# A change to a kernel

A Trainium2 kernel in Tile. Each change is traced through the code before it is run; then its result is given, and at the end why.

## The inputs

From the reference program:

~~~python
D_MODEL = 1024
BATCH = 1
SEQ = 512
DEPTH = 2
D_MIX = D_MODEL
D_S5 = D_MIX // 2
S5_GROUP = 16
S5_GROUPS = D_S5 // S5_GROUP
S5_STATE = 64
DT_MIN = 0.001
DT_MAX = 0.1
D_GLA = D_MIX - D_S5
GLA_HEADS = 4
GLA_DV = D_GLA // GLA_HEADS
GLA_DK = GLA_DV // 2
GLA_KDIM = GLA_HEADS * GLA_DK
GLA_GATE_RANK = 16
GLA_GATE_NORM = 16.0
GLA_CHUNK = 64
D_IN = D_S5 + 2 * GLA_KDIM + 2 * D_GLA + GLA_GATE_RANK
D_FF = 256 * (-(-(8 * D_MODEL) // (3 * 256)))
EPS = 1e-6
kernel_name = "hymba_s5_gla_hybrid_trunk"
_drawn_inputs = setup_inputs
def setup_inputs(seed: int = 0) -> dict:
    key = jax.random.key(seed)
    ks = jax.random.split(key, 22)
    n_idx = jnp.arange(S5_STATE, dtype=jnp.float32)
    lam_im = jnp.broadcast_to(jnp.pi * n_idx, (DEPTH, S5_GROUPS, S5_STATE))
    return {
        'x': _normal(ks[0], (BATCH, SEQ, D_MODEL), 1.0),
        'norm_mix': 1.0 + _normal(ks[1], (DEPTH, D_MODEL), 0.02),
        'w_in': _normal(ks[2], (DEPTH, D_MODEL, D_IN), D_MODEL ** -0.5),
        's5_lam_re': -0.5 + _normal(ks[3], (DEPTH, S5_GROUPS, S5_STATE), 0.01),
        's5_lam_im': lam_im + _normal(ks[4], (DEPTH, S5_GROUPS, S5_STATE), 0.01),
        's5_b_re': _normal(ks[5], (DEPTH, S5_GROUPS, S5_STATE, S5_GROUP), (2 * S5_GROUP) ** -0.5),
        's5_b_im': _normal(ks[6], (DEPTH, S5_GROUPS, S5_STATE, S5_GROUP), (2 * S5_GROUP) ** -0.5),
        's5_c_re': _normal(ks[7], (DEPTH, S5_GROUPS, S5_GROUP, S5_STATE), S5_STATE ** -0.5),
        's5_c_im': _normal(ks[8], (DEPTH, S5_GROUPS, S5_GROUP, S5_STATE), S5_STATE ** -0.5),
        's5_d': _normal(ks[9], (DEPTH, D_S5), 1.0),
        's5_log_step': jax.random.uniform(ks[10], (DEPTH, S5_GROUPS), jnp.float32,
                                          minval=math.log(DT_MIN), maxval=math.log(DT_MAX)),
        's5_w_glu': _normal(ks[11], (DEPTH, D_S5, D_S5), D_S5 ** -0.5),
        's5_b_glu': _normal(ks[12], (DEPTH, D_S5), 0.02),
        's5_out_norm': 1.0 + _normal(ks[13], (DEPTH, D_S5), 0.02),
        'gla_w_gate': _normal(ks[14], (DEPTH, GLA_GATE_RANK, GLA_KDIM), GLA_GATE_RANK ** -0.5),
        'gla_b_gate': _normal(ks[15], (DEPTH, GLA_KDIM), 0.1),
        'gla_out_norm': 1.0 + _normal(ks[16], (DEPTH, D_GLA), 0.02),
        'w_out': _normal(ks[17], (DEPTH, D_MIX, D_MODEL), D_MIX ** -0.5),
        'norm_ffn': 1.0 + _normal(ks[18], (DEPTH, D_MODEL), 0.02),
        'w_ffn_in': _normal(ks[19], (DEPTH, D_MODEL, 2 * D_FF), D_MODEL ** -0.5),
        'w_ffn_out': _normal(ks[20], (DEPTH, D_FF, D_MODEL), D_FF ** -0.5),
        'norm_final': 1.0 + _normal(ks[21], (D_MODEL,), 0.02),
    }
def setup_inputs(seed=0):
    import zlib
    import numpy as np
    out = dict(_drawn_inputs(seed))
    spreads = {}
    factors = {'s5_lam_re': 8.0,
     's5_b_glu': 7.353,
     's5_out_norm': 3.119,
     'gla_out_norm': 5.718,
     'norm_ffn': 3.112,
     'norm_final': 2.749}
    for name, (base, spread) in spreads.items():
        noise = np.random.default_rng([zlib.crc32(name.encode()), seed]).standard_normal(out[name].shape)
        drawn = base * np.exp(spread * noise) if base else spread * noise
        out[name] = __import__('jax').numpy.asarray(drawn.astype(out[name].dtype))
    for name, factor in factors.items():
        out[name] = (out[name] * factor).astype(out[name].dtype)
    return out
~~~

## The kernel

This version passes the check below. Parts that the changes do not touch are left out, as marked.

~~~python
import math
from contextlib import ExitStack
import numpy as np
import concourse.bass as bass
import concourse.tile as tile
from concourse import mybir
from concourse._compat import with_exitstack
F32 = mybir.dt.float32
F32R = mybir.dt.float32r
U32 = mybir.dt.uint32
AF = mybir.ActivationFunctionType
ALU = mybir.AluOpType
P = 128
L = 512
DM = 1024
KD = DM // P
DEPTH = 2
D_IN = 2064
DFF = 2816
NFF = DFF // P
EPS = 1e-6
NCH = 8
TS = 4
CS = 16
NB = 4
UB = 8
FF_PARTS = (3, 4, 5, 5, 5)
O_Q, O_K, O_V, O_G, O_R = 512, 768, 1024, 1536, 2048
SMALL = {}
# ... lines 30 to 36 left out
NSMALL = _off
NHEAD = SMALL["wgate"][0]
NROT = 16 + P // 16
CONST = {}
# ... lines 41 to 44 left out
NCONST = _off
NCST = NCONST - NROT
def ff_plan():
    parts = []
    n0 = 0
    for n in FF_PARTS:
        parts.append(list(range(n0, n0 + n)))
        n0 += n
    return parts
def out_order(kk):
    order = []
    head = [(n, k) for n in range(2) for k in kk[:-1]] + [(n, kk[-1]) for n in range(2)]
    order += head
    for n in range(2, KD):
        order += [(n, k) for k in kk]
    return order
def block_order():
    order = [("in", k, n * P) for k in range(KD) for n in range(2)]
    for n in (2, 3):
        order += [("in", k, n * P) for k in range(KD)]
    for n in (0, 2, 1, 3):
        order += [("in", k, O_Q + n * P) for k in range(KD)]
    for n in range(4):
        order += [("in", k, O_G + n * P) for k in range(KD)]
    for k in range(KD):
        order += [("in", k, O_V + n * P) for n in range(4)]
    for n in range(4):
        order += [("glu", k, n * P) for k in range(4)]
    for half in range(2):
        for n in range(KD):
            order += [("out", 4 * half + k, n * P) for k in range(4)]
    parts = ff_plan()
    def ff_in(j):
        r = []
        for base in (0, DFF):
            r += [("fin", k, base + j * P) for k in range(KD)]
        return r
    for i, part in enumerate(parts):
        order += [b for j in (part if i == 0 else part[1:]) for b in ff_in(j)]
        if i + 1 < len(parts):
            order += ff_in(parts[i + 1][0])
        order += [("fout", k, n * P) for n, k in out_order(part)]
    return order
ORDER = block_order()
BIDX = {b: i for i, b in enumerate(ORDER)}
NUNIT = len(ORDER) // UB
assert NUNIT * UB == len(ORDER) and len(BIDX) == len(ORDER)
class Weights:
    LOOK = 2
    def __init__(self, tc, pool, src):
        self.tc, self.nc, self.pool, self.src = tc, tc.nc, pool, src
        self.raw, self.split = {}, {}
        self.next_raw = self.next_split = 0
    def load(self, upto):
        while self.next_raw <= min(upto, DEPTH * NUNIT - 1):
            u = self.next_raw
            t = self.pool.tile([P, UB * P], F32, tag="raw", name=f"raw{u}", bufs=2)
            self.raw[u] = t
            self.next_raw += 1
            self.nc.sync.dma_start(t, self.src[u])
    def head(self):
        raw = self.raw.pop(0)
        hi = self.pool.tile([P, UB * P], F32R, tag="whi", name="whi0", bufs=3)
        lo = self.pool.tile([P, UB * P], F32R, tag="wlo", name="wlo0", bufs=3)
        self.split[0] = (hi, lo)
        self.next_split = 1
        for a, b in ((0, 2), (2, 8)):
            s = slice(a * P, b * P)
            self.nc.scalar.copy(hi[:, s], raw[:, s])
            self.nc.vector.tensor_tensor(lo[:, s], raw[:, s], hi[:, s].bitcast(F32), op=ALU.subtract)
            yield
    def ensure(self, u):
        while self.next_split <= min(u + self.LOOK, DEPTH * NUNIT - 1):
            v = self.next_split
            self.load(v + 1)
            raw = self.raw.pop(v)
            hi = self.pool.tile([P, UB * P], F32R, tag="whi", name=f"whi{v}", bufs=3)
            lo = self.pool.tile([P, UB * P], F32R, tag="wlo", name=f"wlo{v}", bufs=3)
            self.nc.scalar.copy(hi, raw)
            with self.tc.high_priority():
                self.nc.vector.tensor_tensor(lo, raw, hi.bitcast(F32), op=ALU.subtract)
            self.split[v] = (hi, lo)
            self.next_split += 1
            self.split.pop(v - 6, None)
    def tick(self):
        if self.at % UB == UB - 1:
            self.ensure(self.at // UB + 1)
    def get(self, l, blk, width=1):
        b = BIDX[blk]
        u = l * NUNIT + b // UB
        s = (b % UB) * P
        self.ensure(u)
        self.at = l * NUNIT * UB + b + width - 1
        hi, lo = self.split[u]
        return hi[:, s:s + width * P], lo[:, s:s + width * P]
@with_exitstack
def tile_trunk(
# ... lines 142 to 151 left out
):
    nc = tc.nc
    PS = bass.MemoryType.PSUM
    cp = ctx.enter_context(tc.tile_pool(name="cp", bufs=1))
    wp = ctx.enter_context(tc.tile_pool(name="wp", bufs=1))
    ap = ctx.enter_context(tc.tile_pool(name="ap", bufs=1))
    pp = ctx.enter_context(tc.tile_pool(name="pp", bufs=1, space=PS))
    NACT = 47
    def act(name, dt=F32, shape=(P, L)):
        return ap.tile(list(shape), dt, tag="act", name=name, bufs=NACT)
    def psum(name, tag="mm"):
        return pp.tile([P, L], F32, tag=tag, name=name, bufs=4)
    W = Weights(tc, wp, wst)
    xall = cp.tile([P, NHEAD + KD * L], F32, name="xall")
    xT = [xall[:, NHEAD + k * L:NHEAD + (k + 1) * L] for k in range(KD)]
    cst = cp.tile([P, NCST], F32, name="cst")
    sml = [cp.tile([P, NSMALL], F32, name=f"sml{l}") for l in range(DEPTH)]
    lam = cp.tile([P, 3, DEPTH, 16], F32, name="lam")
    cidx_t = cp.tile([P, NROT], F32, name="cidx_t")
    ones = cp.tile([P, P], F32, name="ones")
    bias = cp.tile([P, 4], F32, name="bias")
    b_eps, b_one, b_hpi = bias[:, 0:1], bias[:, 1:2], bias[:, 2:3]
    loaded = [None]
    def table(name):
        if loaded[0] != name:
            nc.scalar.preload_act_table_set(name)
            loaded[0] = name
    GELU = "gelu_apprx_tanh_and_others"
    LNEXP, SILU = "natural_log_exp_and_others", "silu_and_others"
    def startup():
        table(LNEXP)
        raw0 = wp.tile([P, UB * P], F32, tag="raw", name="raw0", bufs=2)
        W.raw[0], W.next_raw = raw0, 1
# ... lines 185 to 208 left out
    def S(l, n):
        a, b = SMALL[n]
        if l == 0 and b <= NHEAD:
            return xall[:, a:b]
        return sml[l][:, a:b]
    Wk = cp.tile([P, 16, 2, P], F32, name="Wk")
    Vx = cp.tile([P, 16, 2, TS, 2, 16], F32, name="Vx")
    Tz = cp.tile([P, 16, P], F32, name="Tz")
    cosT = cp.tile([P, 16, P], F32, name="cosT")
    sinT = cp.tile([P, 16, P], F32, name="sinT")
    M, A, SB = ALU.mult, ALU.add, ALU.subtract
    RND = 1.5 * 2.0 ** 23
    NS = DEPTH * 16
    sp = {}
    def prep_small():
        v = nc.vector
        def st(n):
            sp[n] = cp.tile([P, NS], F32, name=f"sp_{n}")
# ... lines 227 to 252 left out
        PIF = 3.1415925
# ... lines 254 to 296 left out
    def bcast(a, shape, axis):
        return a.unsqueeze(axis).to_broadcast(list(shape))
    def spv(n, l):
        return sp[n][:, 16 * l:16 * l + 16]
    g3 = [P, 16, 16]
    def v3(t, i=0):
        return t[:, 256 * i:256 * i + 256].rearrange("p (a b) -> p a b", a=16)
    def v4(t):
        return t.rearrange("p (a b) -> p a b", a=4)
    def prep_load(l):
        bcs = []
        for i in range(2):
            t = act(f"bc{l}{i}")
            nc.sync.dma_start(t, s5bc[l][:, 2 * i:2 * i + 2].rearrange("p a b -> p (a b)"))
            bcs.append(t)
        return bcs, zeros(f"bk{l}")
    def zeros(name):
# ... lines 314 to 318 left out
        return r
    def blk4(t):
        return t.rearrange("p (a b c) -> p a b c", a=16, b=2)
    def cplx(e, l, xr, xi, yr, yi, dst_r, dst_i, conj=False):
# ... lines 323 to 328 left out
        for o, a, b in dst_r(u[0], u[1]):
            e.tensor_tensor(o, a, b, op=A if conj else SB)
        for o, a, b in dst_i(u[2], u[3]):
            if conj:
                e.tensor_tensor(o, b, a, op=SB)
            else:
                e.tensor_tensor(o, a, b, op=A)
    def halves(t):
        def f(a, b):
            return [
                (t[64 * g:64 * g + 64, :, g, :], a[64 * g:64 * g + 64], b[64 * g:64 * g + 64])
                for g in range(2)
            ]
        return f
    def prep_w(l, e, pl):
        bcs, bk = pl
        bb = act(f"bb{l}")
        bbr, bbi = v3(bb, 0), v3(bb, 1)
        cplx(e, l, v3(bcs[0], 0), v3(bcs[0], 1), spv("fr", l), spv("fi", l),
             lambda a, b: [(bbr, a, b)], lambda a, b: [(bbi, a, b)])
        for g in range(2):
            h = slice(64 * g, 64 * g + 64)
            e.tensor_copy(blk4(bk[0])[h, :, g, :], bbr[h])
            e.tensor_copy(blk4(bk[1])[h, :, g, :], bbi[h])
        yield
        def to_w(t, part, d):
            for q in range(4):
                nc.vector.transpose(
                    Wk[32 * d:32 * d + 32, :, part, 32 * q:32 * q + 32], t[32 * q:32 * q + 32]
                )
        def flat(t):
# ... lines 360 to 365 left out
        for n in (2, 3, 1):
# ... lines 367 to 369 left out
            if n > 1:
                cplx(nc.gpsimd, l, bbr, bbi, spv(f"a{n}r", l), spv(f"a{n}i", l),
                     halves(blk4(w[0])), halves(blk4(w[1])))
        to_w(bk[0], 0, 3)
        yield
        to_w(bk[1], 1, 3)
        yield
        cplx(e, l, bbr, bbi, spv("a1r", l), spv("a1i", l), halves(blk4(ws[1][0])), halves(blk4(ws[1][1])))
        yield
        for n in (1, 2, 3):
            for i in range(2):
                to_w(ws[n][i], i, 3 - n)
                yield
    def prep_v(l, e, pl):
        bcs, bk = pl
        ck = zeros(f"ck{l}")
        cr, nci = v3(bcs[1], 0), v3(bcs[1], 1)
        nc.scalar.mul(nci, nci, -1.0)
        for g in range(2):
            h = slice(64 * g, 64 * g + 64)
            nc.scalar.copy(blk4(ck[0])[h, :, g, :], cr[h])
            nc.scalar.copy(blk4(ck[1])[h, :, g, :], nci[h])
        for n in (1, 2, 3, 4):
            cplx(e, l, cr, nci, spv(f"a{n}r", l), spv(f"a{n}i", l),
                 halves(Vx[:, :, 0, n - 1]), halves(Vx[:, :, 1, n - 1]), conj=True)
            yield
        idd = act(f"idd{l}")
        nc.vector.tensor_tensor(
            idd[0:32].rearrange("p (a b) -> p a b", a=16), bcast(C("ident")[0:32, 0:32], [32, 16, 32], 1),
            bcast(S(l, "dskip")[0:32], [32, 16, 32], 2), op=M,
        )
        yield
        for b in range(NB):
            ps = psum(f"kt{l}{b}")
            for j in range(4):
                pr = 4 * b + j
                o = j * P
                for part in range(2):
                    nc.tensor.matmul(
                        ps[0:32, o:o + 32], bk[part][:, 32 * pr:32 * pr + 32],
                        ck[part][:, 32 * pr:32 * pr + 32], start=(part == 0), stop=(part == 1),
                    )
                for part in range(2):
                    nc.tensor.matmul(
                        ps[0:32, o + 32:o + P], bk[part][:, 32 * pr:32 * pr + 32],
                        Vx[:, pr, part, 0:3].rearrange("p a b c -> p (a b c)"),
                        start=(part == 0), stop=(part == 1),
                    )
            sl = slice(4 * b, 4 * b + 4)
            kv = v4(ps)
            for t in range(TS):
                h, c = slice(32 * t, 32 * t + 32), 32 * t + 32
                with tc.high_priority():
                    nc.vector.tensor_tensor(
                        Tz[h, sl, c - 32:c], kv[0:32, :, 0:32],
                        idd[0:32, P * b:P * b + P].rearrange("p (a b) -> p a b", a=4), op=A,
                    )
                if c < P:
                    nc.scalar.copy(Tz[h, sl, c:P], kv[0:32, :, 32:P - 32 * t])
            yield
    def prep_rot(l, e):
        sl = slice(16 * l, 16 * l + 16)
        sh = [P, 16, NROT]
        def v16(t):
            return t[:, 0:16 * NROT].rearrange("p (a b) -> p a b", a=16)
        cidx = bcast(cidx_t, sh, 1)
        f, k, g = act(f"rf{l}"), act(f"rk{l}"), act(f"rg{l}")
        v = nc.vector
        n = 16 * NROT
        v.tensor_tensor(v16(f), cidx, bcast(sp["rhi"][:, sl], sh, 2), op=M)
        v.tensor_scalar(k[:, 0:n], f[:, 0:n], RND, -RND, op0=A, op1=A)
        v.tensor_tensor(f[:, 0:n], f[:, 0:n], k[:, 0:n], op=SB)
        v.tensor_tensor(v16(g), cidx, bcast(sp["rlo"][:, sl], sh, 2), op=M)
        v.tensor_tensor(f[:, 0:n], f[:, 0:n], g[:, 0:n], op=A)
        v.tensor_scalar(k[:, 0:n], f[:, 0:n], RND, -RND, op0=A, op1=A)
        v.tensor_tensor(f[:, 0:n], f[:, 0:n], k[:, 0:n], op=SB)
        yield
        table(SILU)
        nc.scalar.activation(k[:, 0:n], f[:, 0:n], AF.Abs)
        nc.scalar.activation(g[:, 0:n], f[:, 0:n], AF.Sin, scale=6.283185)
        nc.scalar.activation(k[:, 0:n], k[:, 0:n], AF.Sin, scale=-6.283185, bias=b_hpi)
        yield
        for b in range(NB):
            so = slice(4 * b, 4 * b + 4)
            full = [P, 4, P // 16, 16]
            def fine(t):
                return v16(t)[:, so, 0:16].unsqueeze(2).to_broadcast(full)
            def coarse(t):
                return v16(t)[:, so, 16:NROT].unsqueeze(3).to_broadcast(full)
            def tv(t):
                return t.rearrange("p a (x y) -> p a x y", y=16)
            t = act(f"rt{l}{b}")
            tw = t.rearrange("p (a x y) -> p a x y", a=4, y=16)
            co, si = tv(cosT[:, so]), tv(sinT[:, so])
            e.tensor_tensor(co, coarse(k), fine(k), op=M)
            e.tensor_tensor(tw, coarse(g), fine(g), op=M)
            e.tensor_tensor(co, co, tw, op=SB)
            e.tensor_tensor(si, coarse(g), fine(k), op=M)
            e.tensor_tensor(tw, coarse(k), fine(g), op=M)
            e.tensor_tensor(si, si, tw, op=A)
            yield
    def mm3(ps, whi, wlo, xh, xl, start, stop):
        nc.tensor.matmul(ps, whi, xh, start=start, stop=False)
        nc.tensor.matmul(ps, whi, xl, start=False, stop=False)
        nc.tensor.matmul(ps, wlo, xh, start=False, stop=stop)
    def split(name, src, gain=None):
        hi, lo = act(name + "h", F32R), act(name + "l", F32R)
        if gain is None:
            nc.scalar.copy(hi, src)
            nc.vector.tensor_tensor(lo, src, hi.bitcast(F32), op=ALU.subtract)
        else:
            nc.scalar.activation(hi, src, AF.Copy, scale=gain)
            nc.vector.scalar_tensor_tensor(
                lo, src, gain, hi.bitcast(F32), op0=ALU.mult, op1=ALU.subtract
            )
        return hi, lo
    class SumSq:
        def __init__(self, name):
            self.acc, self.name, self.eng = None, name, nc.gpsimd
        def add(self, src, scale=1.0):
            t = act(f"sq_{self.name}")
            nc.scalar.activation(t, src, AF.Square, scale=scale)
            if self.acc is None:
                self.acc = t
            else:
                self.eng.tensor_tensor(self.acc, self.acc, t, op=ALU.add)
    def rstd_of(sq, n, name, sq2=None):
        ps = psum(f"ss_{name}", "aux")
        nc.tensor.matmul(ps, ones, sq, start=True, stop=sq2 is None)
        if sq2 is not None:
            nc.tensor.matmul(ps, ones, sq2, start=False, stop=True)
        r = act(f"rs_{name}")
        table(LNEXP)
        nc.scalar.activation(r, ps, AF.Ln, scale=1.0 / n, bias=b_eps)
        nc.scalar.activation(r, r, AF.Exp, scale=-0.5)
        return r
    class XPrep:
        def __init__(self, l, which):
            self.h, self.l, self.gain = {}, {}, S(l, which)
            self.ss = SumSq(f"x{l}{which}")
        def split(self, k):
            self.h[k], self.l[k] = split(f"x{k}", xT[k], self.gain[:, k:k + 1])
        def add(self, k):
            self.split(k)
            self.ss.add(xT[k])
    wrs, wraw = {}, {}
    def wr_load(l):
        wraw[l] = act(f"wrr{l}", F32, (P, KD, 16))
        nc.sync.dma_start(wraw[l], wr[l])
    def r_weights(l):
        raw = wraw.pop(l)
        t = wrs[l] = cp.tile([P, KD, 2, 16], F32R, tag="wrs", name=f"wrs{l}")
        nc.scalar.copy(t[:, :, 0], raw)
        nc.vector.tensor_tensor(t[:, :, 1], raw, t[:, :, 0].bitcast(F32), op=SB)
# ... lines 524 to 527 left out
    def mix(l, xp, nxt, bg):
        def dense(blkf, name):
            ps = psum(name)
            for k in range(KD):
                hi, lo = W.get(l, blkf(k))
                mm3(ps, hi, lo, xp.h[k], xp.l[k], k == 0, k == KD - 1)
            W.tick()
            flush()
            return ps
# ... lines 537 to 542 left out
        R = {}
        def norm():
# ... lines 545 to 551 left out
            rcol = R["rcol"] = cp.tile([P, 4], F32, tag="rcol", name=f"rcol{l}")
# ... lines 553 to 560 left out
        U = {}
# ... lines 562 to 567 left out
        def u_pair():
            ps = pair(lambda k: ("in", k, 0), lambda k: ("in", k, P), f"u{l}")
            r_tile()
            u_copy(0, ps[0])
            norm()
            with tc.high_priority():
                nc.vector.tensor_tensor(R["r"], R["psr"][0:32], R["rstd"][0:32], op=M)
            u_copy(1, ps[1])
            for b in range(2):
                u_scale(b)
        def u_tile(b, mid=None):
            ps = dense(lambda k: ("in", k, b * P), f"u{l}{b}")
            if mid is not None:
                mid()
            u_evac(b, ps)
# ... lines 583 to 630 left out
        def gate_b(hp):
# ... lines 632 to 637 left out
            d = dec[hp] = cp.tile([P, NCH], F32, tag=f"dec{hp}", name=f"dec{l}{hp}")
# ... lines 639 to 648 left out
        def k_tile(hp):
            ps = dense(lambda k: ("in", k, O_K + hp * P), f"k{l}{hp}")
            _, ei, ee = E[hp]
            t = act(f"k{l}{hp}")
            nc.vector.tensor_tensor(t, ps, R["rstd"], op=M)
            nc.vector.tensor_tensor(ei, t, ei, op=M)
            nc.vector.tensor_tensor(ee, t, ee, op=M)
            ki[hp], ke[hp] = ei, ee
        rot = {}
        def s5_fwd(b):
            ps = [psum(f"x{l}{b}{i}", "aux") for i in range(2)]
            for part in range(2):
                for j in range(4):
                    nc.tensor.matmul(
                        ps[part][:, j * P:(j + 1) * P], Wk[:, 4 * b + j, part], U[b][:, j],
                        start=True, stop=True,
                    )
            co = cosT[:, 4 * b:4 * b + 4].rearrange("p a b -> p (a b)")
            si = sinT[:, 4 * b:4 * b + 4].rearrange("p a b -> p (a b)")
            v = nc.vector
            a1, a2, a3, a4 = (act(f"ro{l}{b}{i}") for i in range(4))
            v.tensor_tensor(a1, ps[0], co, op=M)
            v.tensor_tensor(a4, ps[0], si, op=M)
            v.tensor_tensor(a2, ps[1], si, op=M)
            v.tensor_tensor(a3, ps[1], co, op=M)
            pe = nc.gpsimd
            pe.tensor_tensor(a1, a1, a2, op=A)
            pe.tensor_tensor(a3, a3, a4, op=SB)
            for dst, src in ((a2, a1), (a4, a3)):
                for j in range(4):
                    cs = slice(j * P, (j + 1) * P)
                    c = 16 * l + 4 * b + j
                    v.tensor_tensor_scan(
                        dst[:, cs], sp["mag4"][:, c:c + 1].to_broadcast([P, P]), src[:, cs], 0.0, M, A
                    )
            rot[b] = (a1, a2, a3, a4, co, si)
        sst5 = {}
        def s5_back(b):
            a1, a2, a3, a4, co, si = rot.pop(b)
            v = nc.vector
            b1, b2 = act(f"rp{l}{b}0"), act(f"rp{l}{b}1")
            sr, sm = act(f"sr{l}{b}"), act(f"sm{l}{b}")
            nc.gpsimd.memset(v4(sr)[:, :, 0:1], 0.0)
            nc.gpsimd.memset(v4(sm)[:, :, 0:1], 0.0)
            v.tensor_tensor(a1, a2, co, op=M)
            v.tensor_tensor(a3, a4, si, op=M)
            pe = nc.gpsimd
            pe.tensor_tensor(
                v4(sr)[:, :, 1:P], v4(a1)[:, :, 0:P - 1], v4(a3)[:, :, 0:P - 1], op=SB
            )
            v.tensor_tensor(b1, a2, si, op=M)
            v.tensor_tensor(b2, a4, co, op=M)
            pe.tensor_tensor(
                v4(sm)[:, :, 1:P], v4(b1)[:, :, 0:P - 1], v4(b2)[:, :, 0:P - 1], op=A
            )
            sst5[b] = (sr, sm)
        y, yh = {}, {}
        def s5_y(b):
            sr, sm = sst5.pop(b)
            ps = psum(f"y{l}{b}", "aux")
            for j in range(4):
                o = ps[:, j * P:(j + 1) * P]
                pr = 4 * b + j
                cs = slice(j * P, (j + 1) * P)
                nc.tensor.matmul(o, Tz[:, pr], U[b][:, j], start=True, stop=False)
                for part, s_ in ((0, sr), (1, sm)):
                    nc.tensor.matmul(
                        o, Vx[:, pr, part].rearrange("p a b c -> p (a b c)"), s_[:, cs],
                        start=False, stop=(part == 1),
                    )
            t_ = y[b] = act(f"y{l}{b}")
            table(GELU)
            yv = ntc(t_)
            for j in range(4):
                for t in range(TS):
                    nc.scalar.activation(
                        yv[32 * j:32 * j + 32, :, t, :],
                        ps[32 * t:32 * t + 32, j * P:(j + 1) * P].rearrange("p (n c) -> p n c", n=NCH),
                        AF.Gelu_apprx_tanh,
                    )
        v_sb = []
        def v_tiles(mid):
            flush()
            vps = [psum(f"v{l}{m}") for m in range(4)]
            for k in range(KD):
                hi, lo = W.get(l, ("in", k, O_V), 4)
                for m in range(4):
                    ms = slice(m * P, (m + 1) * P)
                    nc.tensor.matmul(vps[m], xp.h[k][:, ms], hi, start=(k == 0), stop=False)
                    nc.tensor.matmul(vps[m], xp.h[k][:, ms], lo, start=False, stop=False)
                    nc.tensor.matmul(vps[m], xp.l[k][:, ms], hi, start=False, stop=(k == KD - 1))
                W.tick()
                for f in mid.get(k, ()):
                    f()
            for m in range(4):
                t = act(f"v{l}{m}")
                nc.scalar.mul(t, vps[m], R["rcol"][:, m:m + 1])
                v_sb.append(t)
        keT, Sst, upds = [], [], {}
        def ke_t(hp):
            ps = psum(f"kT{l}{hp}", "aux")
            for m in range(4):
                ms = slice(m * P, (m + 1) * P)
                nc.tensor.transpose(ps[:, ms], ke[hp][:, ms], C("ident"))
            t = act(f"keT{l}{hp}")
            nc.scalar.copy(t, ps)
            keT.append(t)
        def upd_a(hp):
            sst = [act(f"sst{l}{hp}{i}", F32, (P, 4, P)) for i in range(2)]
            Sst.append(sst)
            ups = [psum(f"up{l}{hp}{par}", "aux") for par in range(2)]
            for n in range(NCH - 1):
                tk = slice(64 * (n % 2), 64 * (n % 2) + 64)
                for e in range(2):
                    nc.tensor.matmul(
                        ups[n % 2][64 * e:64 * e + 64, (n // 2) * P:(n // 2 + 1) * P],
                        keT[hp][tk, (n // 2) * P + 64 * e:(n // 2) * P + 64 * e + 64],
                        v_sb[n // 2][tk, (2 * hp + e) * P:(2 * hp + e + 1) * P],
                        start=True, stop=True,
                    )
            upds[hp] = ups
        def upd_b(hp):
            ups, sst = upds.pop(hp), Sst[hp]
            for n in range(NCH - 1):
                up = ups[n % 2][:, (n // 2) * P:(n // 2 + 1) * P]
                nxt_s = sst[(n + 1) // 4][:, (n + 1) % 4]
                if n == 0:
                    nc.vector.tensor_copy(nxt_s, up)
                else:
                    nc.vector.scalar_tensor_tensor(
                        nxt_s, sst[n // 4][:, n % 4], dec[hp][:, n:n + 1], up, op0=M, op1=A,
                    )
        scT = {}
        def score(h):
            hp, dk = h // 2, slice(64 * (h % 2), 64 * (h % 2) + 64)
            t = act(f"sc{l}{h}")
            nc.gpsimd.memset(t, 0.0)
            ps = psum(f"sc{l}{h}", "aux")
            for m in range(4):
                ms = slice(m * P, (m + 1) * P)
                nc.tensor.matmul(ps[:, ms], ki[hp][dk, ms], qd[hp][dk, ms], start=True, stop=True)
            nc.vector.copy_predicated(v4(t), bcast(C("causal"), [P, 4, P], 1).bitcast(U32), v4(ps))
            scT[h] = t
        sg = {}
        def g_tile(h):
            ps = dense(lambda k: ("in", k, O_G + h * P), f"g{l}{h}")
            g = act(f"g{l}{h}")
            nc.vector.tensor_tensor(g, ps, R["rstd"], op=M)
            t = act(f"th{l}{h}")
            if loaded[0] != SILU:
                table(GELU)
            nc.scalar.activation(t, g, AF.Tanh, scale=0.5)
            late.append(lambda: nc.vector.scalar_tensor_tensor(g, t, 1.0, g, op0=A, op1=M))
            sg[h] = g
        o_sb = {}
        def o_tile(h):
            hp, dk = h // 2, slice(64 * (h % 2), 64 * (h % 2) + 64)
            ps = psum(f"o{l}{h}")
            for m in range(4):
                ms = slice(m * P, (m + 1) * P)
                nc.tensor.matmul(
                    ps[:, ms], v_sb[m][:, h * P:(h + 1) * P], scT[h][:, ms], start=True, stop=False,
                )
                for n in (2 * m, 2 * m + 1):
                    if n == 0:
                        continue
                    ns = slice(n * 64, n * 64 + 64)
                    nc.tensor.matmul(
                        ps[:, ns], Sst[hp][n // 4][dk, n % 4], qd[hp][dk, ns],
                        start=False, stop=(n % 2 == 1),
                    )
            o, sq = act(f"o{l}{h}"), act(f"os{l}{h}")
            nc.scalar.copy(o, ps)
            nc.scalar.activation(sq, ps, AF.Square)
            o_sb[h] = (o, sq)
        hbias = cp.tile([P, 4], F32, tag="hb", name=f"hb{l}")
        hg = cp.tile([P, 8], F32, tag="hg", name=f"hg{l}")
        ss = SumSq(f"s5{l}")
        go, s5o = {}, {}
        def glu(n, *mid):
            if n == 0:
                nc.vector.tensor_scalar(hbias, S(l, "bglu"), 0.5, None, op0=M)
                nc.vector.tensor_scalar(hg[:, 0:4], S(l, "s5n"), 0.5, None, op0=M)
                nc.vector.tensor_scalar(hg[:, 4:8], S(l, "glan"), 0.5, None, op0=M)
            ps = psum(f"gl{l}{n}")
            for k in range(4):
                hi, lo = W.get(l, ("glu", k, n * P))
                mm3(ps, hi, lo, yh[k][0], yh[k][1], k == 0, k == 3)
                if k < len(mid):
                    mid[k]()
            t = act(f"gt{l}{n}")
            table(GELU)
            nc.scalar.activation(t, ps, AF.Tanh, scale=0.5, bias=hbias[:, n:n + 1])
            nc.vector.scalar_tensor_tensor(t, t, 1.0, y[n], op0=A, op1=M)
            s5o[n] = split(f"so{l}{n}", t, hg[:, n:n + 1])
            ss.add(t, 0.5)
        def gla_out(h):
            r = rstd_of(o_sb[h][1], P, f"gla{l}{h}")
            o = o_sb[h][0]
            nc.vector.tensor_tensor(o, o, r, op=M)
            nc.vector.scalar_tensor_tensor(o, o, hg[:, 4 + h:5 + h], sg[h], op0=M, op1=M)
            go[h] = split(f"go{l}{h}", o)
        def s5_norm():
            R["s5"] = rstd_of(ss.acc, 512, f"s5{l}")
        wops = {}
        def s5_evac(n, ps):
            t = act(f"wo{l}{n}")
            nc.vector.tensor_tensor(t, ps, R["s5"], op=M)
            nc.vector.tensor_tensor(xT[n], xT[n], t, op=A)
        def w_out(half, src, n):
            ps = psum(f"wo{l}{half}{n}")
            for k in range(4):
                hi, lo = W.get(l, ("out", 4 * half + k, n * P))
                mm3(ps, hi, lo, src[k][0], src[k][1], k == 0, k == 3)
            if half == 0:
                if n == 1:
                    s5_norm()
                    s5_evac(0, wops.pop(0))
                if n == 0:
                    wops[n] = ps
                else:
                    s5_evac(n, ps)
            else:
                nc.vector.tensor_tensor(xT[n], xT[n], ps, op=A)
                nxt.add(n)
        if l > 0:
            u_pair()
            u_tile(2)
            gate_a(0)
            gate_a(1)
            gate_c(0)
            gate_c(1)
            u_tile(3, lambda: (gate_b(0), gate_b(1)))
            s5_fwd(0)
            q_tile(0)
            s5_back(0)
            s5_fwd(1)
            k_tile(0)
            s5_y(0)
            q_tile(1)
            s5_back(1)
            s5_fwd(2)
            k_tile(1)
            s5_y(1)
            s5_back(2)
            s5_fwd(3)
            g_tile(0)
            ke_t(0)
            ke_t(1)
# ... lines 898 to 900 left out
            g_tile(2)
            s5_y(3)
            g_tile(3)
            v_tiles({k: [lambda h=k - 2: score(h)] for k in (2, 3, 4, 5)})
        else:
            region.enter_context(tc.manual_schedule(engines={mybir.EngineType.DVE}))
            u_pair()
            bg()
            u_tile(2)
            bg()
            gate_a(0)
            gate_a(1)
            u_tile(3, lambda: (gate_c(0), gate_c(1)))
            bg()
            q_tile(0, lambda: (gate_b(0), gate_b(1)))
            bg()
            k_tile(0)
            bg()
            q_tile(1)
            bg()
            k_tile(1)
            bg()
            g_tile(0)
            bg()
            ke_t(0)
            g_tile(1)
            ke_t(1)
            bg()
            g_tile(2)
            s5_fwd(0)
            bg()
            region.close()
            s5_back(0)
            g_tile(3)
            bg()
            s5_fwd(1)
            v_tiles({
                1: [lambda: s5_y(0), lambda: s5_back(1), lambda: s5_fwd(2)],
                4: [lambda: s5_y(1), lambda: s5_back(2), lambda: s5_fwd(3)],
                5: [lambda: score(0)],
                6: [lambda: score(1)],
                7: [lambda: s5_y(2), lambda: s5_back(3), lambda: score(2), lambda: score(3)],
            })
        for b in range(NB - 1 if l == 0 else NB):
            if b in y:
                yh[b] = split(f"yg{l}{b}", y[b])
        upd_a(0)
        upd_b(0)
        if l == 0:
            s5_y(3)
        if l == 0:
            for b in range(NB):
                if b not in yh:
                    yh[b] = split(f"yg{l}{b}", y[b])
        glu(0, lambda: upd_a(1))
        upd_b(1)
        glu(1, lambda: o_tile(0))
        glu(2, lambda: o_tile(1))
        glu(3, lambda: o_tile(2))
        o_tile(3)
        for n in range(KD):
            w_out(0, s5o, n)
            if n < 4:
                gla_out(n)
        for n in range(KD):
            w_out(1, go, n)
    def ffn(l, xp, nxt, bg):
        parts = ff_plan()
        rstd = [None]
        hs = {}
        def ff_in(j):
            pg, pu = psum(f"fg{l}{j}"), psum(f"fu{l}{j}")
            first = rstd[0] is None
            ks = [range(KD - 1), (KD - 1,)] if first else [range(KD)]
            for kk in ks:
                for base, ps in ((0, pg), (DFF, pu)):
                    for k in kk:
                        hi, lo = W.get(l, ("fin", k, base + j * P))
                        mm3(ps, hi, lo, xp.h[k], xp.l[k], k == 0, k == KD - 1)
            if first:
                rstd[0] = rstd_of(xp.ss.acc, DM, f"ffn{l}")
            g, u = act(f"fg{l}{j}"), act(f"fu{l}{j}")
            nc.vector.tensor_tensor(g, pg, rstd[0], op=M)
            table(SILU)
            nc.scalar.activation(g, g, AF.Silu)
            nc.vector.tensor_tensor(u, pu, rstd[0], op=M)
            nc.vector.tensor_tensor(u, g, u, op=M)
            hs[j] = split(f"h{l}{j}", u)
            bg()
        def ff_out(part, last):
            ps = {}
            for n, k in out_order(part):
                if n not in ps:
                    ps[n] = psum(f"fo{l}{n}")
                hi, lo = W.get(l, ("fout", k, n * P))
                mm3(ps[n], hi, lo, hs[k][0], hs[k][1], k == part[0], k == part[-1])
                if k == part[-1]:
                    nc.vector.tensor_tensor(xT[n], xT[n], ps[n], op=A)
                    if last:
                        nxt.add(n)
        for i, part in enumerate(parts):
            for j in (part if i == 0 else part[1:]):
                ff_in(j)
            if i + 1 < len(parts):
                ff_in(parts[i + 1][0])
            ff_out(part, i + 1 == len(parts))
    class Final:
        def __init__(self):
            self.ss = SumSq("fin")
            self.g = {}
        def add(self, k):
            if k < KD - 1:
                self.ss.add(xT[k])
            else:
                self.last = act("sqlast")
                nc.scalar.activation(self.last, xT[k], AF.Square)
            t = self.g[k] = act(f"fg{k}")
            nc.gpsimd.tensor_scalar(t, xT[k], S(0, "nfin")[:, k:k + 1], None, op0=M)
# ... lines 1019 to 1021 left out
    def drain(g):
        for _ in g:
            pass
    with tc.manual_schedule(engines={mybir.EngineType.PE, mybir.EngineType.Activation, mybir.EngineType.SP}):
        startup()
        xp = XPrep(0, "nmix")
# ... lines 1028 to 1031 left out
        for k in range(KD):
# ... lines 1033 to 1038 left out
            if k > 2:
                xp.ss.add(xT[k - 3])
        W.LOOK = 2
        next(small_)
        r_weights(0)
        for k in range(KD - 3, KD):
            xp.ss.add(xT[k])
        pl = prep_load(0)
        nc.sync.dma_start(cst, const[:, 0:NCST])
        drain(small_)
        next(rots)
        nc.gpsimd.memset(Vx, 0.0)
        nc.gpsimd.memset(Tz, 0.0)
        nc.sync.dma_start(sml[1], small[1])
        pw_ = prep_w(0, nc.vector, pl)
        pv_ = prep_v(0, nc.gpsimd, pl)
        for _ in range(2):
            next(pv_)
        step0 = [0]
        BG_W = (1, 1, 1, 2, 1, 1, 1, 1, 1, 1)
        def bg0():
            i = step0[0]
            step0[0] += 1
            for _ in range(BG_W[i] if i < len(BG_W) else 0):
                next(pw_, None)
            if i == 4:
                next(rots)
            if i in (2, 3, 6, 7, 8, 9, 10):
                next(pv_, None)
            if i in (5, 6, 7, 8):
                next(rots)
            if i == 10:
                drain(pv_)
        for l in range(DEPTH):
            xf = XPrep(l, "nffn")
            mix(l, xp, xf, bg0)
            if l + 1 < DEPTH:
                xp = XPrep(l + 1, "nmix")
                side = {}
                def bg1():
                    if not side:
                        wr_load(l + 1)
                        side["pl"] = prep_load(l + 1)
                        return
                    if "g" not in side:
                        r_weights(l + 1)
                        side["g"] = chain(
                            prep_w(l + 1, nc.gpsimd, side["pl"]),
                            prep_v(l + 1, nc.gpsimd, side["pl"]),
                            prep_rot(l + 1, nc.gpsimd),
                        )
                    next(side["g"], None)
                    next(side["g"], None)
                ffn(l, xf, xp, bg1)
                drain(side["g"])
            else:
                fin = Final()
                ffn(l, xf, fin, lambda: None)
        r = rstd_of(fin.ss.acc, DM, "fin", fin.last)
        for k in range(KD):
            e = nc.gpsimd if k % 3 == 2 else nc.vector
            e.tensor_tensor(fin.g[k], fin.g[k], r, op=M)
            (nc.sync if k % 2 else nc.scalar).dma_start(out[:, k], fin.g[k])
def tokens():
    n, t, c = np.meshgrid(np.arange(NCH), np.arange(TS), np.arange(CS), indexing="ij")
    return (64 * n + TS * c + t).ravel()
def lay_out(a):
    f = {k: np.asarray(v) for k, v in a.items()}
    perm = tokens()
    xt = np.empty((P, NHEAD + KD * L), np.float32)
    xt[:, NHEAD:] = f["x"][0][perm].T.reshape(KD, P, L).transpose(1, 0, 2).reshape(P, KD * L)
    mats = {"in": "w_in", "glu": "s5_w_glu", "out": "w_out", "fin": "w_ffn_in", "fout": "w_ffn_out"}
    wst = np.empty((DEPTH, NUNIT, P, UB, P), np.float32)
    for l in range(DEPTH):
        for i, (m, k, c) in enumerate(ORDER):
            wst[l, i // UB, :, i % UB] = f[mats[m]][l, k * P:(k + 1) * P, c:c + P]
    wst = wst.reshape(DEPTH * NUNIT, P, UB * P)
    wr = f["w_in"][:, :, O_R:].reshape(DEPTH, KD, P, 16).transpose(0, 2, 1, 3)
    small = np.zeros((DEPTH, P, NSMALL), np.float32)
    def put(l, n, v):
        a0, b0 = SMALL[n]
        small[l, :v.shape[0], a0:b0] = v
    def gp(v):
        return v.reshape(16, 2, 64).transpose(1, 2, 0).reshape(P, 16)
    s5l = np.empty((P, 3, DEPTH, 16), np.float32)
    s5bc = np.empty((DEPTH, P, 4, 16, 16), np.float32)
    for l in range(DEPTH):
        put(l, "nmix", f["norm_mix"][l].reshape(KD, P).T)
        put(l, "nffn", f["norm_ffn"][l].reshape(KD, P).T)
        put(l, "nfin", f["norm_final"].reshape(KD, P).T)
        put(l, "s5n", f["s5_out_norm"][l].reshape(4, P).T)
        put(l, "glan", f["gla_out_norm"][l].reshape(4, P).T)
        put(l, "bglu", f["s5_b_glu"][l].reshape(4, P).T)
        put(l, "bgate", f["gla_b_gate"][l].reshape(2, P).T)
        put(l, "dskip", np.tile(f["s5_d"][l].reshape(16, 32).T, (TS, 1)))
# ... lines 1134 to 1152 left out
_INS = ["xt", "wst", "wr", "small", "s5l", "s5bc", "const"]
def kernel(**inputs):
# ... lines 1155 to 1159 left out
    for name in _INS:
        arrays[f"in_{name}_dram"] = arr[name]
        args.append(nc.dram_tensor(f"in_{name}_dram", arr[name].shape, F32, kind="ExternalInput").ap())
    args.append(nc.dram_tensor("out_0_dram", (P, KD, L), F32, kind="ExternalOutput").ap())
# ... lines 1164 to 1171 left out
~~~

## The check

Each version is built for the chip and then run in the instruction-level simulator with its race detector on. The run must end, and the outputs must be finite and agree with the reference within bounds. A version can fail by a data race, a semaphore race, a deadlock, NaN or inf, wrong values, a read of memory that it has not written, or a refusal by the build. The simulator fills memory that was never written with NaN and refuses most reads of bytes that still belong to an earlier tile. Tile gives a tile its slot at its first write; tiles of one tag take their slots in the order in which the code first writes them, while other ready work may be reordered; a deadlock over slots is found when the kernel is built.

## Change 1, to the kernel above

~~~diff
--- before.py
+++ after.py
@@ -58,6 +58,7 @@
     for n in range(2, KD):
         order += [(n, k) for k in kk]
     return order
+TAIL = [("glu", n) for n in range(4)] + [("s5", n) for n in range(KD)] + [("gla", n) for n in range(KD)]
 def block_order():
     order = [("in", k, n * P) for k in range(KD) for n in range(2)]
     for n in (2, 3):
@@ -68,11 +69,11 @@
         order += [("in", k, O_G + n * P) for k in range(KD)]
     for k in range(KD):
         order += [("in", k, O_V + n * P) for n in range(4)]
-    for n in range(4):
-        order += [("glu", k, n * P) for k in range(4)]
-    for half in range(2):
-        for n in range(KD):
-            order += [("out", 4 * half + k, n * P) for k in range(4)]
+    for what, n in TAIL:
+        if what == "glu":
+            order += [("glu", k, n * P) for k in range(4)]
+        else:
+            order += [("out", 4 * (what == "gla") + k, n * P) for k in range(4)]
     parts = ff_plan()
     def ff_in(j):
         r = []
@@ -88,7 +89,7 @@
 ORDER = block_order()
 BIDX = {b: i for i, b in enumerate(ORDER)}
 NUNIT = len(ORDER) // UB
-assert NUNIT * UB == len(ORDER) and len(BIDX) == len(ORDER)
+assert NUNIT * UB == len(ORDER) == len(BIDX)
 class Weights:
     LOOK = 2
     def __init__(self, tc, pool, src):
@@ -346,11 +347,11 @@
         bbr, bbi = v3(bb, 0), v3(bb, 1)
         cplx(e, l, v3(bcs[0], 0), v3(bcs[0], 1), spv("fr", l), spv("fi", l),
              lambda a, b: [(bbr, a, b)], lambda a, b: [(bbi, a, b)])
+        yield
         for g in range(2):
             h = slice(64 * g, 64 * g + 64)
-            e.tensor_copy(blk4(bk[0])[h, :, g, :], bbr[h])
-            e.tensor_copy(blk4(bk[1])[h, :, g, :], bbi[h])
-        yield
+            nc.scalar.copy(blk4(bk[0])[h, :, g, :], bbr[h])
+            nc.scalar.copy(blk4(bk[1])[h, :, g, :], bbi[h])
         def to_w(t, part, d):
             for q in range(4):
                 nc.vector.transpose(
@@ -400,7 +401,7 @@
         )
         yield
         for b in range(NB):
-            ps = psum(f"kt{l}{b}")
+            ps = psum(f"kt{l}{b}", "aux")
             for j in range(4):
                 pr = 4 * b + j
                 o = j * P
@@ -417,15 +418,13 @@
                     )
             sl = slice(4 * b, 4 * b + 4)
             kv = v4(ps)
-            for t in range(TS):
-                h, c = slice(32 * t, 32 * t + 32), 32 * t + 32
-                with tc.high_priority():
-                    nc.vector.tensor_tensor(
-                        Tz[h, sl, c - 32:c], kv[0:32, :, 0:32],
-                        idd[0:32, P * b:P * b + P].rearrange("p (a b) -> p a b", a=4), op=A,
-                    )
-                if c < P:
-                    nc.scalar.copy(Tz[h, sl, c:P], kv[0:32, :, 32:P - 32 * t])
+            nc.vector.tensor_tensor(
+                Tz[0:32, sl, 0:32], kv[0:32, :, 0:32],
+                idd[0:32, P * b:P * b + P].rearrange("p (a b) -> p a b", a=4), op=A,
+            )
+            nc.scalar.copy(Tz[0:32, sl, 32:P], kv[0:32, :, 32:P])
+            for t in range(1, TS):
+                nc.scalar.copy(Tz[32 * t:32 * t + 32, sl, 32 * t:P], Tz[0:32, sl, 0:P - 32 * t])
             yield
     def prep_rot(l, e):
         sl = slice(16 * l, 16 * l + 16)
@@ -742,7 +741,10 @@
                     f()
             for m in range(4):
                 t = act(f"v{l}{m}")
-                nc.scalar.mul(t, vps[m], R["rcol"][:, m:m + 1])
+                if m % 2:
+                    nc.vector.tensor_scalar(t, vps[m], R["rcol"][:, m:m + 1], None, op0=M)
+                else:
+                    nc.scalar.mul(t, vps[m], R["rcol"][:, m:m + 1])
                 v_sb.append(t)
         keT, Sst, upds = [], [], {}
         def ke_t(hp):
@@ -794,12 +796,16 @@
             ps = dense(lambda k: ("in", k, O_G + h * P), f"g{l}{h}")
             g = act(f"g{l}{h}")
             nc.vector.tensor_tensor(g, ps, R["rstd"], op=M)
+            sg[h] = g
+            if l == 0:
+                table(SILU)
+                nc.scalar.activation(g, g, AF.Silu)
+                return
             t = act(f"th{l}{h}")
             if loaded[0] != SILU:
                 table(GELU)
             nc.scalar.activation(t, g, AF.Tanh, scale=0.5)
             late.append(lambda: nc.vector.scalar_tensor_tensor(g, t, 1.0, g, op0=A, op1=M))
-            sg[h] = g
         o_sb = {}
         def o_tile(h):
             hp, dk = h // 2, slice(64 * (h % 2), 64 * (h % 2) + 64)
@@ -823,13 +829,12 @@
             o_sb[h] = (o, sq)
         hbias = cp.tile([P, 4], F32, tag="hb", name=f"hb{l}")
         hg = cp.tile([P, 8], F32, tag="hg", name=f"hg{l}")
+        nc.vector.tensor_scalar(hbias, S(l, "bglu"), 0.5, None, op0=M)
+        nc.vector.tensor_scalar(hg[:, 0:4], S(l, "s5n"), 0.5, None, op0=M)
+        nc.vector.tensor_scalar(hg[:, 4:8], S(l, "glan"), 0.5 if l else 1.0, None, op0=M)
         ss = SumSq(f"s5{l}")
         go, s5o = {}, {}
         def glu(n, *mid):
-            if n == 0:
-                nc.vector.tensor_scalar(hbias, S(l, "bglu"), 0.5, None, op0=M)
-                nc.vector.tensor_scalar(hg[:, 0:4], S(l, "s5n"), 0.5, None, op0=M)
-                nc.vector.tensor_scalar(hg[:, 4:8], S(l, "glan"), 0.5, None, op0=M)
             ps = psum(f"gl{l}{n}")
             for k in range(4):
                 hi, lo = W.get(l, ("glu", k, n * P))
@@ -850,27 +855,29 @@
             go[h] = split(f"go{l}{h}", o)
         def s5_norm():
             R["s5"] = rstd_of(ss.acc, 512, f"s5{l}")
-        wops = {}
+        held = []
+        def w_gla(n):
+            ps = psum(f"wo{l}g{n}")
+            for k in range(4):
+                hi, lo = W.get(l, ("out", 4 + k, n * P))
+                mm3(ps, hi, lo, go[k][0], go[k][1], k == 0, k == 3)
+            nc.vector.tensor_tensor(xT[n], xT[n], ps, op=A)
+            nxt.add(n)
         def s5_evac(n, ps):
             t = act(f"wo{l}{n}")
             nc.vector.tensor_tensor(t, ps, R["s5"], op=M)
             nc.vector.tensor_tensor(xT[n], xT[n], t, op=A)
-        def w_out(half, src, n):
-            ps = psum(f"wo{l}{half}{n}")
+        def w_s5(n):
+            ps = psum(f"wo{l}s{n}")
             for k in range(4):
-                hi, lo = W.get(l, ("out", 4 * half + k, n * P))
-                mm3(ps, hi, lo, src[k][0], src[k][1], k == 0, k == 3)
-            if half == 0:
-                if n == 1:
-                    s5_norm()
-                    s5_evac(0, wops.pop(0))
-                if n == 0:
-                    wops[n] = ps
-                else:
-                    s5_evac(n, ps)
-            else:
-                nc.vector.tensor_tensor(xT[n], xT[n], ps, op=A)
-                nxt.add(n)
+                hi, lo = W.get(l, ("out", k, n * P))
+                mm3(ps, hi, lo, s5o[k][0], s5o[k][1], k == 0, k == 3)
+            held.append((n, ps))
+            if n == 1:
+                s5_norm()
+            if n >= 1:
+                while held:
+                    s5_evac(*held.pop(0))
         if l > 0:
             u_pair()
             u_tile(2)
@@ -921,49 +928,58 @@
             k_tile(1)
             bg()
             g_tile(0)
+            ke_t(0)
             bg()
-            ke_t(0)
             g_tile(1)
             ke_t(1)
             bg()
             g_tile(2)
-            s5_fwd(0)
+            bg()
+            g_tile(3)
             bg()
             region.close()
-            s5_back(0)
-            g_tile(3)
-            bg()
-            s5_fwd(1)
             v_tiles({
-                1: [lambda: s5_y(0), lambda: s5_back(1), lambda: s5_fwd(2)],
-                4: [lambda: s5_y(1), lambda: s5_back(2), lambda: s5_fwd(3)],
-                5: [lambda: score(0)],
-                6: [lambda: score(1)],
-                7: [lambda: s5_y(2), lambda: s5_back(3), lambda: score(2), lambda: score(3)],
+                0: [bg],
+                1: [lambda: s5_fwd(0), bg],
+                2: [lambda: s5_back(0), bg],
+                3: [lambda: score(0), lambda: s5_fwd(1)],
+                4: [lambda: score(1), lambda: s5_back(1), bg],
+                5: [lambda: s5_y(0), lambda: s5_fwd(2)],
+                6: [lambda: s5_y(1), lambda: s5_back(2), lambda: s5_fwd(3), bg],
             })
-        for b in range(NB - 1 if l == 0 else NB):
-            if b in y:
-                yh[b] = split(f"yg{l}{b}", y[b])
+            s5_back(3)
+            score(2)
+            s5_y(2)
+            score(3)
+        def y_split(b):
+            yh[b] = split(f"yg{l}{b}", y[b])
+        for b in range(NB if l > 0 else 2):
+            y_split(b)
         upd_a(0)
         upd_b(0)
         if l == 0:
             s5_y(3)
-        if l == 0:
-            for b in range(NB):
-                if b not in yh:
-                    yh[b] = split(f"yg{l}{b}", y[b])
-        glu(0, lambda: upd_a(1))
-        upd_b(1)
-        glu(1, lambda: o_tile(0))
-        glu(2, lambda: o_tile(1))
-        glu(3, lambda: o_tile(2))
-        o_tile(3)
-        for n in range(KD):
-            w_out(0, s5o, n)
-            if n < 4:
-                gla_out(n)
-        for n in range(KD):
-            w_out(1, go, n)
+            y_split(2)
+            y_split(3)
+        hooks = {
+            ("glu", 0): lambda: upd_a(1),
+            ("glu", 1): lambda: o_tile(0),
+            ("glu", 2): lambda: o_tile(1),
+            ("glu", 3): lambda: o_tile(2),
+        }
+        after = {
+            ("glu", 0): lambda: upd_b(1),
+            ("glu", 3): lambda: o_tile(3),
+        }
+        after.update({("s5", n): lambda n=n: gla_out(n) for n in range(4)})
+        for key in TAIL:
+            what, n = key
+            if what == "glu":
+                glu(n, *([hooks[key]] if key in hooks else []))
+            else:
+                (w_gla if what == "gla" else w_s5)(n)
+            if key in after:
+                after[key]()
     def ffn(l, xp, nxt, bg):
         parts = ff_plan()
         rstd = [None]
@@ -1055,7 +1071,7 @@
         for _ in range(2):
             next(pv_)
         step0 = [0]
-        BG_W = (1, 1, 1, 2, 1, 1, 1, 1, 1, 1)
+        BG_W = (2, 1, 0, 1, 1, 1, 1, 1, 1, 1, 1)
         def bg0():
             i = step0[0]
             step0[0] += 1
@@ -1063,11 +1079,11 @@
                 next(pw_, None)
             if i == 4:
                 next(rots)
-            if i in (2, 3, 6, 7, 8, 9, 10):
+            if i in (2, 3, 10, 12, 13, 14, 15):
                 next(pv_, None)
-            if i in (5, 6, 7, 8):
+            if i in (5, 6, 10, 11):
                 next(rots)
-            if i == 10:
+            if i == 15:
                 drain(pv_)
         for l in range(DEPTH):
             xf = XPrep(l, "nffn")
@@ -1078,7 +1094,7 @@
                 def bg1():
                     if not side:
                         wr_load(l + 1)
-                        side["pl"] = prep_load(l + 1)
+                        side["pl"], side["n"] = prep_load(l + 1), 0
                         return
                     if "g" not in side:
                         r_weights(l + 1)
@@ -1087,9 +1103,11 @@
                             prep_v(l + 1, nc.gpsimd, side["pl"]),
                             prep_rot(l + 1, nc.gpsimd),
                         )
-                    next(side["g"], None)
-                    next(side["g"], None)
-                ffn(l, xf, xp, bg1)
+                    side["n"] += 1
+                    for _ in range(1 if side["n"] < 8 else 2):
+                        next(side["g"], None)
+                with tc.manual_schedule(engines={mybir.EngineType.DVE}):
+                    ffn(l, xf, xp, bg1)
                 drain(side["g"])
             else:
                 fin = Final()
~~~

### Trace

1. The diff, hunk by hunk.
   - `TAIL` now generates the glu/out part of `block_order`. The assert is rewritten.
   - `prep_w`: the first `yield` moves ahead of the `bk` copies, and those copies go to ACT.
   - `prep_v`: `kt` moves from PSUM tag "mm" to "aux". `Tz` is written once in partitions 0:32, then copied SBUF to SBUF by ACT.
   - `v_tiles`: odd `m` is scaled on DVE.
   - `g_tile`: layer 0 uses `AF.Silu` in place. `hbias`/`hg` are written when `mix` starts, with `hg[:, 4:8]` scaled by 1.0 in layer 0.
   - `w_out` is split into `w_s5` and `w_gla`, with a `held` list.
   - Layer 0 schedule: `bg` calls run inside `v_tiles`, and `s5_*`/`score` calls move.
   - The tail is driven by `hooks`/`after`. `BG_W` and the `bg0` indices change. `bg1` is paced by `side["n"]`, and `ffn` of layer 0 runs under a DVE manual schedule.

2. Weight order. `TAIL` lists glu 0..3, s5 0..7, gla 0..7. The block keys are `4 * (what == "gla") + k`, so k is 0..3 for all eight n, then 4..7 for all eight n, which is the old sequence. The consuming loop walks the same `TAIL`, so each `W.get` meets its unit in order. Closed.

3. `bg` count in layer 0: u_pair 0, u2 1, u3 2, q0 3, k0 4, q1 5, k1 6, g0 7, g1 8, g2 9, g3 10. In `v_tiles`, k=0 gives 11, k=1 gives 12, k=2 gives 13, k=4 gives 14 and k=6 gives 15. The sixteenth call, i=15, is the last index that `bg0` names.

4. `prep_w`: are all of `Wk`'s writes traced before `s5_fwd(0)`? The printed yields are one after `cplx`, one after `to_w(bk[0])`, one after `to_w(bk[1])`, one after the a1 `cplx`, then six. That is ten, and the final `next` makes eleven. `BG_W` sums to 2+1+0+1·8 = 11, as the old one did. The tenth segment falls at i=9, before `v_tiles`, where `s5_fwd(0)` runs at k=1. `bk` is filled at i=0 and read by a `kt` matmul at i=12. Some lines of `prep_w` are left out (367-369); the unchanged sum of 11 agrees with the count.

5. `prep_v`: two `next` calls beforehand give n=1 and n=2. i=2 gives n=3, i=3 gives n=4, i=10 gives `idd`, and i=12, 13, 14, 15 give b=0..3.
   - `s5_y(0)` at k=5 needs b=0 (k=1).
   - `s5_y(1)` at k=6 needs b=1 (k=2).
   - `s5_y(2)` after the loop needs b=2 (k=4).
   - `s5_y(3)` needs b=3 (k=6).
   
   Every producer precedes its reader.

6. `prep_rot`: one `next` beforehand, i=4 the Sin, then i=5, 6, 10, 11 for b=0..3, which is six yields in all. `s5_fwd(0)` at k=1, `s5_fwd(1)` at k=3 (b=1 at i=6), `s5_fwd(2)` at k=5 and `s5_fwd(3)` at k=6 all come after their tables.

7. s5 order: fwd0 k1, back0 k2, fwd1 k3, back1 k4, y0 k5, fwd2 k5, y1 k6, back2 k6, fwd3 k6, then `s5_back(3)`, `s5_y(2)`, and `s5_y(3)` after `upd_b(0)`. `sst5.pop` and `rot.pop` always find their key. `y_split` takes 0 and 1 first, then 2 and 3, and `y` holds each by then. For layer 1 the old code also had to fill all four in the first loop, since its second loop was for `l == 0` only.

8. PSUM: can a `kt` tile wait for ever inside `v_tiles`? `vps` holds all four "mm" banks until the end. `kt` now asks for "aux", also four banks, so it does not wait on them. At k=1, `s5_fwd(0)` takes two and `kt` one; k=2 takes another; `score(0)` then needs one released by the DVE reads `v.tensor_tensor(a1, ps[0], ...)`. Those precede it in the code and need only act slots.

9. Are 47 act slots enough for that? Layer 0 at k=4: xp.h/l 16, U 4, qd 2, ki 2, keT 2, sg 4 is 30. `bk` 2, `ck` 2, `idd` 1 make 35. sr0/sm0 make 37, sc0/sc1 39, and fwd1's four a-tiles 43. `s5_back(1)` writes sr and sm, giving 45. `b1` and `b2` are first written after `a1` and `a3` have gone into the `pe.tensor_tensor` that fills `sr`, so those two can be released; even without that the count is 47. `q_tile` and the gates are partly left out, so the 30 is an inference from `_, ei, ee = E[hp]`. If one or two more were live, `sr`'s subtraction would still free a1/a3 before `b1`, and Pool is not held to code order there.

10. Later trips: y0 frees sr0, sm0 and U0, so k=5 peaks near 42 and k=6 near 43. The four `v` tiles come after the last read of `xp`. Earlier, at i=3, `ws` 2, `bb`, `bk`, `ck`, rot 3, xp 16, U 4 and E 6 match the old set, as both versions reach the a1 `cplx` at i=3. At i=4 one more `ws` tile is held than before, but `bb` and `bcs[1]` are gone.

11. FFN of layer 0, slower pacing: n=1..7 take one segment each, then two. At j=7: xp 16, hs 10, rstd 1, g/u 2, `bcs[1]` 1, `bk` 2, about 32. At j=12: hs 12, `ck` 2, `bk` 2, `idd` 1 with xp, rstd and g/u, about 36. 22 calls give up to 7+28 = 35 segments for about 25, and `drain` finishes any rest.

12. Does a DVE order fixed by the code close a cycle in `ffn`? `lo` of unit u+2 needs the slot of unit u-1, whose matmuls come earlier in the code, except the k=7 matmuls of the first `ff_in`, which come later but need nothing traced after that `lo`. Transposes wait for Pool results traced earlier. The other waits point backwards. Layer 0's `mix` already nested the same manual region.

13. `Tz` values: the old row block t had kv[0:32]+idd at columns 32t:32t+32 and kv[32:P-32t] after it. The new block copies `Tz[0:32, sl, 0:P - 32 * t]` to columns 32t:P, which is the same numbers. Source partitions 0:32 and destination 32t on are disjoint. Both sides are SBUF, legal for ACT, and Tile orders the DVE write, the ACT write and the copies.

14. `v` on DVE: one PSUM tensor input, a [P,1] scalar in SBUF, output in SBUF. The Trainium skill's PSUM page allows one PSUM tensor input and does not count pointer scalars. DVE and ACT read different banks, since each `vps[m]` fills one.

15. Gate arithmetic: layer 0 has silu(g) with gain 1.0. Layer 1 keeps (tanh(g/2)+1)·g with 0.5. They are equal. `table(SILU)` precedes the activation, and `ffn` already uses Silu with that set. `g` is written by DVE before being read in place.

16. `hbias`/`hg` early: who fills the columns of `xall` that `S` returns for layer 0? `sml[1]` is loaded before `mix`. The load of `xall` is in a left-out part (`startup` or near it); the printed `mix` lines issue no such load. In layer 1 the tags "hb"/"hg" reuse slots whose readers (`glu`, `gla_out`) ended in layer 0.

17. Tail: `held` keeps n=0, then n=1 calls `s5_norm()` and evacuates both in order. `gla_out(n)` follows s5 n=0..3, before any `w_gla` reads `go`. `upd_b(1)` follows glu 0, before `o_tile(2)`, and `o_tile(3)` follows glu 3. The default argument `n=n` binds properly.

18. Weighing: no printed line fails. The riskiest accesses are the act slots at `s5_back(1)` inside `v_tiles`, closed by `b1` coming after the `sr` subtraction. The forecast is a pass, with a slot deadlock as the leading alternative.

Verdict before the run: it passes the check (chance of passing: 82 in 100).

### Result

The version passed the check.

## Why change 1 passed

A near version deadlocked:

~~~text
DeadlockException: Deadlock detected!
Tile hb1_4823 (needed by I-5883, InstTensorScalarPtr from kernel.py::832) is waiting for a slot of tag 'hb' of pool 'cp' (bufs=1); all of that tag's slots are held by hb0_291.
Tile hg1_4824 (needed by I-5884, InstTensorScalarPtr from kernel.py::833) is waiting for a slot of tag 'hg' of pool 'cp' (bufs=1); all of that tag's slots are held by hg0_292.
Tile kt00_1066 (needed by I-1067, InstMatmult from kernel.py::412) is waiting for a slot of tag 'mm' of pool 'pp' (bufs=4); all of that tag's slots are held by v00_1004, v01_1005, v02_1006, v03_1007.
[cut]
~~~

From that version to this one (the hunks that bear on the fault; 16 others are left out):

~~~diff
--- before.py
+++ after.py
@@ -405,5 +402,5 @@
         yield
         for b in range(NB):
-            ps = psum(f"kt{l}{b}")
+            ps = psum(f"kt{l}{b}", "aux")
             for j in range(4):
                 pr = 4 * b + j
@@ -826,11 +830,10 @@
         hbias = cp.tile([P, 4], F32, tag="hb", name=f"hb{l}")
         hg = cp.tile([P, 8], F32, tag="hg", name=f"hg{l}")
+        nc.vector.tensor_scalar(hbias, S(l, "bglu"), 0.5, None, op0=M)
+        nc.vector.tensor_scalar(hg[:, 0:4], S(l, "s5n"), 0.5, None, op0=M)
+        nc.vector.tensor_scalar(hg[:, 4:8], S(l, "glan"), 0.5 if l else 1.0, None, op0=M)
         ss = SumSq(f"s5{l}")
         go, s5o = {}, {}
         def glu(n, *mid):
-            if n == 0:
-                nc.vector.tensor_scalar(hbias, S(l, "bglu"), 0.5, None, op0=M)
-                nc.vector.tensor_scalar(hg[:, 0:4], S(l, "s5n"), 0.5, None, op0=M)
-                nc.vector.tensor_scalar(hg[:, 4:8], S(l, "glan"), 0.5, None, op0=M)
             ps = psum(f"gl{l}{n}")
             for k in range(4):
~~~

The riskiest place is `prep_v`'s `kt` tile, now first written inside `v_tiles`. `vps` takes four tiles of tag "mm", which has `bufs=4`, and keeps them until the scaling after k=7. `bg` with i=12 runs at k=1 and traces the first `kt` matmul. PE follows code order under `manual_schedule`, so that matmul stands before the V matmuls that must finish before a bank can be freed.

With `psum(f"kt{l}{b}")`, the near version asked for a fifth "mm" tile while the `v` tiles held all four. The message names the pair: `kt00_1066` waits for tag 'mm', held by `v00_1004` to `v03_1007`. The deciding rule comes from the code and the message: a slot cannot be granted when its release lies behind the waiter on the same ordered engine. The waits of `hb1_4823` and `hg1_4824` on layer 0's tiles are likely consequences, since layer 0's readers come later than the stuck matmul.

`psum(f"kt{l}{b}", "aux")` draws from the other four slots, which `s5_fwd`, `score` and `s5_y` release as their readers run. The earlier passing kernel also used "mm" for `kt`, but there the `bg` calls with i=7 to 10 traced all four `kt` tiles before `v_tiles`. That near version with only the tag changed: not run.

On a chip. No chip run of this version is shown, and a pass in the simulator leaves that open.

The trace in hindsight. The forecast was right. Step 8 decided it: "`vps` holds all four "mm" banks until the end", while `kt` asks for "aux". Step 10 is false: "k=5 peaks near 42 and k=6 near 43"; on step 9's own base, `s5_fwd(2)` at k=5 reaches 43 and y1 at k=6 reaches 44, both within 47. Step 9's "xp.h/l 16" at k=4 is too high: the V matmuls of k=0 to 3 are the last reads of eight of those tiles and precede `s5_fwd(1)` on PE, so the error only adds slack. Step 9's base of 30 also rests partly on left-out `q_tile` and gates; step 6 on the left-out definition of `rots`; step 4 partly on left-out `prep_w` lines. The pass settles the open doubts about act slots and about the columns of `xall` being loaded before `hbias` and `hg` read them.

To carry over. When background work is moved into a loop whose accumulators hold every slot of a PSUM tag, check which tag each moved tile draws from and whether the slots' release lies behind it on an engine kept in code order.
